# A change to a kernel

A Trainium2 kernel in Tile. Each change is traced through the code before it is run; then its result is given, and at the end why.

## The inputs

From the reference program:

~~~python
D_MODEL = 1024
BATCH = 1
SEQ = 256
DEPTH = 2
HEAD_DIM = 64
ROPE_DIM = HEAD_DIM // 4
ROPE_THETA = 500000.0
N_FOX_HEADS = 8
N_DSA_HEADS = 8
N_MOBA_HEADS = D_MODEL // HEAD_DIM
DSA_KV_RANK = 128
DSA_NOPE_DIM = HEAD_DIM - ROPE_DIM
DSA_V_DIM = HEAD_DIM
N_IDX_HEADS = 4
IDX_DIM = 64
DSA_TOPK_MAX = 256
MOBA_BLOCK = 256
MOBA_TOPB_MAX = 3
D_FF = 2816
CONV_WIDTH = 3
Q_BLOCK = 128
MOBA_Q_CHUNK = 16
EPS = 1e-6
N_EVEN = (DEPTH + 1) // 2
N_ODD = DEPTH // 2
FOX_WIDTH = N_FOX_HEADS * HEAD_DIM
DSA_WIDTH = N_DSA_HEADS * HEAD_DIM
EVEN_SIZES = (FOX_WIDTH, FOX_WIDTH, FOX_WIDTH, N_FOX_HEADS, DSA_WIDTH, DSA_KV_RANK, ROPE_DIM,
              N_IDX_HEADS * IDX_DIM, IDX_DIM, N_IDX_HEADS)
EVEN_IN_DIM = sum(EVEN_SIZES)
ODD_IN_DIM = 3 * N_MOBA_HEADS * HEAD_DIM
DEPTH_2 = 1
CHUNK = 64
QBLK = 128
P_DIM = 256
MLA_HEADS = 8
Q_LORA = 256
KV_LORA = 128
NOPE_D = 64
ROPE_D = 32
V_D = 64
ROPE_THETA_2 = 10000.0
ML_HEADS = 4
ML_HD = 128
ML_W = ML_HEADS * ML_HD
CONV_K = 4
def setup_inputs(seed=0):
    out = dict(first_inputs(seed))
    for name, value in second_inputs(seed + 1).items():
        if name != "x":
            out[name + "_2"] = value
    return out
def setup_inputs(seed=0):
    import zlib
    import numpy as np
    out = dict(_drawn_inputs(seed))
    spreads = {}
    factors = {'g_ckv': 4.686,
     'conv_b': 3.63,
     'q_norm_g_2': 3.416,
     'kv_norm_g_2': 2.883,
     'b_igate_2': 200.0,
     'b_router_group_2': 38.053,
     'b_router_expert_2': 15.023,
     'norm_ple_g_2': 68.219,
     'conv_b_2': 4.767,
     'mh_norm_g_2': 3.902,
     'ml_skip_2': 6.017,
     'norm_ffn_g_2': 3.465}
    for name, (base, spread) in spreads.items():
        noise = np.random.default_rng([zlib.crc32(name.encode()), seed]).standard_normal(out[name].shape)
        drawn = base * np.exp(spread * noise) if base else spread * noise
        out[name] = __import__('jax').numpy.asarray(drawn.astype(out[name].dtype))
    for name, factor in factors.items():
        out[name] = (out[name] * factor).astype(out[name].dtype)
    return out
~~~

## The kernel

This version passes the check below. Parts that the changes do not touch are left out, as marked.

~~~python
import math
from collections import deque
from contextlib import ExitStack
import numpy as np
import concourse.bass as bass
import concourse.tile as tile
from concourse import mybir
from concourse._compat import with_exitstack
F32 = mybir.dt.float32
F32R = mybir.dt.float32r
BF = mybir.dt.bfloat16
I32 = mybir.dt.int32
AF = mybir.ActivationFunctionType
OP = mybir.AluOpType
AX = mybir.AxisListType
PSUM = bass.MemoryType.PSUM
T = 256
D = 1024
KD = 8
# ... lines 20 to 34 left out
MOST = (1, 2, 1)
LEAD = (8.0, 4.0, 4.0)
SLACK = (0.0, 0.0, 0.0)
NXT = 2
HOLD = (1, 1, 0)
ABUF, LATE = 3, 1
# ... lines 41 to 46 stand in the diff
    WINDOW, BUSY = 3.413, 0.375
    TABLES = {"Exp": "e", "Ln": "l", "Silu": "s", "Tanh": "s", "Sin": "s"}
    def __init__(self):
        self.at = dict.fromkeys(("pe", "act", "dve", "pool", "sp", "dma"), 0.0)
        self.log, self.rings, self.gone = {}, {}, set()
        self.last = self.floor = 0.0
        self.table, self.off = "-", False
        self.duty = {}
    def now(self):
        return max(self.at["pe"], self.floor)
    @staticmethod
    def box(ap):
        st, n = ap.ap[0]
        st = max(st, 1)
        lo = ap.offset % st
        hi = lo + sum((c - 1) * abs(x) for x, c in ap.ap[1:]) + 1
        w = mybir.dt.size(ap.dtype)
        return ap.offset // st, ap.offset // st + n, lo * w, hi * w
# ... lines 65 to 67 left out
    def ready(self, ap, write=False, eng=None):
        p, q, lo, hi = self.box(ap)
        r = 0.0
        shared = ap.space == PSUM
        for (a, b, c, d), w, end, late, e in self.log.get(ap.tensor.name, ()):
# ... lines 73 to 75 left out
    def used(self, ap):
        return max((x[3] for x in self.log.get(ap.tensor.name, ())), default=0.0)
    def note(self, ap, write, end, late, eng):
        b = self.box(ap)
# ... lines 80 to 84 left out
    def born(self, key, bufs, ap):
        ring = self.rings.setdefault(key, [])
        if len(ring) >= bufs:
            t = max((x[3] for x in self.log.get(ring[-bufs], ())), default=0.0)
# ... lines 89 to 91 left out
    def cost(self, eng, what, outs, ins, func):
        n = max(self.size(x) for x in outs + ins)
        if eng == "pe":
            n = self.size(outs[0])
            if ins[0].dtype in (F32R, BF):
# ... lines 97 to 103 stand in the diff
            t = self.TABLES.get(func)
            c = (0.027 if ins[0].space == PSUM else 0.045) + n * 0.887e-3 + 0.1 * (len(ins) - 1) + 0.09 * (len(outs) - 1)
            if t and self.table not in t:
                self.table = t[0]
                c += 1.28
            return c
        if eng == "dve":
            mild = what in ("tensor_scalar", "tensor_copy") and all(x.space != PSUM for x in outs + ins)
# ... lines 112 to 114 left out
    def issue(self, eng, what, outs, ins, func=None):
        for x in outs + ins:
# ... lines 117 to 120 left out
        s = max([self.at[eng]] + [self.ready(x, False, eng) for x in ins] + [self.ready(x, True, eng) for x in outs])
        if eng == "sp":
            self.at["sp"] = s + 0.45
            n = math.prod(c for _, c in outs[0].ap) * 4
            end = max(s + 1.2, self.at["dma"]) + n / 2 ** 20 * 2.91
            self.at["dma"] = end
            late = end + 0.5
        else:
            c = self.cost(eng, what, outs, ins, func)
            if eng == "pe":
                w = int(s / self.WINDOW)
                self.duty[w] = self.duty.get(w, 0.0) + c
                if self.duty.get(w - 1, 0.0) < self.BUSY * self.WINDOW:
# ... lines 134 to 136 left out
            self.at[eng] = end
# ... lines 138 to 140 left out
        for x in outs:
            self.note(x, True, end, late, eng)
class Watched:
    PARTS = {"tensor": "pe", "vector": "dve", "scalar": "act", "gpsimd": "pool", "sync": "sp"}
    def __init__(self, real, clock, name=None):
        self.real, self.clock, self.name = real, clock, name
        if name is None:
            for k, v in self.PARTS.items():
                setattr(self, k, Watched(getattr(real, k), clock, v))
    def tile(self, shape, dt, tag, name, bufs):
        t = self.real.tile(shape, dt, tag=tag, name=name, bufs=bufs)
        self.clock.born((self.name, tag), bufs, t)
        return t
    def __getattr__(self, k):
        f = getattr(self.real, k)
        if self.name is None:
            return f
        def call(*a, **kw):
            aps = [x for x in a if isinstance(x, bass.AP)] + [v for n, v in kw.items()
                                                             if isinstance(v, bass.AP) and n != "accum_out"]
            outs = aps[:1] + [kw[n] for n in ("accum_out",) if n in kw]
            self.clock.issue("sp" if k == "dma_start" else self.name, k, outs, aps[1:],
# ... lines 163 to 165 left out
class Weights:
    def __init__(self, nc, pool, slots):
        self.nc, self.pool = nc, pool
        self.free = deque(f"slot{i}" for i in range(slots))
        self.limit = slots
        self.specs, self.tiles, self.tags = [], {}, {}
        self.loaded = 0
        self.units, self.refs, self.taken = [], {}, 0
        self.parted = [0, 0]
# ... lines 175 to 180 stand in the diff
        self.extra = pool.tile([128, SW], F32R, tag="extra", name="extra", bufs=1)
        self.turns = [0, 0]
    def slot(self, load):
# ... lines 184 to 190 stand in the diff
            self.specs[i](t)
            self.tiles[i] = t
            self.loaded += 1
    def get(self, i):
        return self.tiles[i]
    def done(self, i):
        del self.tiles[i]
        self.free.append(self.tags.pop(i))
        self.pump()
    def hold(self, name, shape=(128, SW), dt=F32):
        tag = self.free.popleft()
# ... lines 202 to 205 left out
    def drop(self, *names):
        for n in names:
            self.free.append(self.held.pop(n))
        self.pump()
    def unit(self, *pieces):
        self.units.append(pieces)
        for s, _, _ in pieces:
            self.refs[s] = self.refs.get(s, 0) + 1
        return len(self.units) - 1
    def buffer(self, part, u):
        n = self.ahead + 3 - part
# ... lines 217 to 219 left out
        return self.pool.tile([128, 1024], F32R, tag=("whi", "wlo")[part], name=("wh", "wl")[part] + str(u), bufs=n - 1)
    def lend(self, *tags):
        self.free.extend(tags)
        self.limit += len(tags)
# ... lines 224 to 226 left out
    def high(self, u):
# ... lines 228 to 231 left out
        for s, src, dst in self.units[u]:
            self.nc.scalar.activation(dst(hi), src(self.tiles[s]), AF.Copy)
        self.pairs[u] = hi, None
    def low(self, u):
# ... lines 236 to 240 left out
        for s, src, dst in self.units[u]:
            x, y, z = src(self.tiles[s]), dst(hi).bitcast(F32), dst(lo)
            n = x.shape[1]
            cut = n * (8 - self.eighths) // 8
            if cut:
                self.nc.vector.tensor_tensor(z[:, :cut], x[:, :cut], y[:, :cut], op=OP.subtract)
            if cut < n:
                self.nc.gpsimd.tensor_tensor(z[:, cut:], x[:, cut:], y[:, cut:], op=OP.subtract)
            self.refs[s] -= 1
        self.pairs[u] = hi, lo
        for s in {s for s, _, _ in self.units[u]}:
            if not self.refs[s]:
                self.done(s)
    def prepare(self, clock, upto=None):
        ahead = self.ahead + self.more
        for part, n in ((0, self.taken + ahead + 1), (1, self.taken + ahead)):
            while self.parted[part] <= min(n, len(self.units) - 1):
                k = self.parted[part]
                if upto is None or k > upto:
                    if any(s not in self.tiles for s, _, _ in self.units[k]) or (part and k not in self.pairs):
                        break
                    if max(clock.ready(self.tiles[s]) for s, _, _ in self.units[k]) > clock.now() + EARLY[self.phase]:
                        break
                (self.high, self.low)[part](k)
                self.parted[part] += 1
                if self.once and k != upto:
                    break
    def force(self, part, u):
        while self.parted[part] <= u:
# ... lines 270 to 275 left out
def kc(t, k, c):
    return t[:, :k * c].rearrange("p (k c) -> p k c", k=k)
@with_exitstack
def tile_two_blocks(ctx: ExitStack, tc: tile.TileContext, a: dict, out: bass.AP):
# ... lines 280 to 282 left out
    sb = Watched(ctx.enter_context(tc.tile_pool(name="sb", bufs=1)), clk, "sb")
    ps = Watched(ctx.enter_context(tc.tile_pool(name="ps", bufs=1, space=PSUM)), clk, "ps")
    def st(shape, dt=F32, tag=None, name=None, bufs=1):
        return sb.tile(list(shape), dt, tag=tag or name, name=name or tag, bufs=bufs)
# ... lines 287 to 295 left out
    def mm(o, l, r, start, stop):
        nc.tensor.matmul(o, l, r, start=start, stop=stop, skip_group_check=True)
    def turn(o, x, n=128):
        nc.tensor.transpose(o, x, ident[:n, :n])
    def tt(o, x, y, op=OP.mult, eng=None):
        (eng or nc.vector).tensor_tensor(o, x, y, op=op)
    def ts(o, x, s1, s2, op0, op1=None):
        if op1 is None:
            nc.vector.tensor_scalar(o, x, s1, None, op0=op0)
        else:
            nc.vector.tensor_scalar(o, x, s1, s2, op0=op0, op1=op1)
    def stt(o, x, s, y, op0, op1):
        nc.vector.scalar_tensor_tensor(o, x, s, y, op0=op0, op1=op1)
    def act(o, x, f, **k):
        nc.scalar.activation(o, x, f, **k)
    def flat(ap, *pairs):
        return bass.AP(tensor=ap.tensor, offset=ap.offset, ap=[list(p) for p in pairs])
    NS = 14
    W = Weights(nc, sb, NS)
# ... lines 315 to 318 left out
    def go(g):
        v = g.gi_frame.f_locals
        x = next((v[k] for k in ("kt", "i", "h", "j", "k", "m") if isinstance(v.get(k), int)), "")
        p = PRI[lay[0]].get(f"{g.__name__}{x}", PRI[lay[0]].get(g.__name__, 0))
        n = next((i for i, e in enumerate(side) if e[2] > p), len(side))
# ... lines 324 to 335 left out
    def tick(most=None, lead=None):
        n = 0
        most = most or MOST[lay[0]]
# ... lines 339 to 366 left out
    def claim(*names):
        while True:
            if names[0] == "P" or names[0][0] == "P":
                names = [("P", n) for n in range(len(probs))]
            for n in sorted(names, key=lambda n: freed.get(n, 0.0)):
                if n not in busy and freed.get(n, 0.0) <= clk.now() + SLACK[lay[0]]:
# ... lines 373 to 375 left out
    BK = [("bank", n) for n in range(4)]
    def free(*names):
# ... lines 378 to 380 left out
    def at_misc():
        while clk.used(last_misc[0]) > clk.now() + SLACK[lay[0]]:
            yield LATER
    def await_(name):
        while name not in state:
            pause()
    def drain():
        while side or waiting:
            pause()
    def finish(g):
        while any(e[0] is g for e in side):
            pause()
    def cols(w, *ranges):
        n = sum(c1 - c0 for c0, c1 in ranges)
        def load(t):
            v = kc(t, KD, n)
            o = 0
            for c0, c1 in ranges:
                nc.sync.dma_start(v[:, :, o:o + c1 - c0], w[:, c0:c1].rearrange("(k p) c -> p k c", p=128))
                o += c1 - c0
        return W.slot(load), n
    def mtile(*parts):
        return W.unit(*[(s, lambda t, w=w, c0=c0, n=n: kc(t, KD, w)[:, :, c0:c0 + n],
                         lambda h, o=o, n=n: kc(h, KD, 128)[:, :, o:o + n]) for (s, w), c0, n, o in parts])
    def vtiles(sl, c0):
        s, w = sl
        return [W.unit((s, lambda t, q=q: kc(t, KD, w)[:, 4 * q:4 * q + 4, c0:c0 + 256],
                        lambda h: kc(h, 4, 256))) for q in range(2)]
    def rows2(w, r0):
        def load(t):
            nc.sync.dma_start(kc(t, 2, 1024), w[r0:r0 + 256, :].rearrange("(k p) c -> p k c", p=128))
        return W.slot(load)
    def rowtile(s, j):
        return W.unit((s, lambda t, j=j: t[:, 1024 * j:1024 * j + 1024], lambda h: h[:, :]))
    def raw(*parts):
        def load(t):
            for c0, n, src in parts:
                nc.sync.dma_start(t[:, c0:c0 + n] if len(src.shape) == 2 else kc(t[:, c0:], src.shape[1], src.shape[2]),
                                  src)
        return W.slot(load)
# ... lines 421 to 426 left out
    def ffn_order(ups, down):
        n = 0
        for j in range(NJ):
            ups(j)
            while j > 1 and n < j and j < NJ - 2 - LATE:
                down(n)
                n += 1
        while n < NJ:
            down(n)
            n += 1
    def ffn_units(l):
        wu, wd = a["w_up"][l], a["w_down"][l]
        sl = []
        for i in range(NJ // 2):
            sl.append((cols(wu, (256 * i, 256 * i + 256)), cols(wu, (FF + 256 * i, FF + 256 * i + 256)),
                       rows2(wd, 256 * i)))
        us = [[None] * 3 for _ in range(NJ)]
        def ups(j):
            sg, su, _ = sl[j // 2]
            us[j][0] = mtile((sg, 128 * (j % 2), 128, 0))
# ... lines 447 to 459 left out
    def fox_units(i):
        sq = cols(w0, (256 * i, 256 * i + 256))
        sk = cols(w0, (512 + 256 * i, 768 + 256 * i))
        for j in range(2):
            PL["fqk"].append((mtile((sq, 128 * j, 128, 0)), mtile((sk, 128 * j, 128, 0))))
# ... lines 465 to 467 left out
    for i, g in enumerate(ORDER0):
# ... lines 469 to 478 left out
    PL["wo0"] = dense_units(a["w_out_even"][0], D)
# ... lines 480 to 483 left out
    for i in range(4):
        sq = cols(w1, (256 * i, 256 * i + 256))
        sk = cols(w1, (1024 + 256 * i, 1280 + 256 * i))
        for j in range(2):
            PL["mqk"].append((mtile((sq, 128 * j, 128, 0)), mtile((sk, 128 * j, 128, 0))))
    PL["wo1"] = dense_units(a["w_out_odd"][0], D)
# ... lines 490 to 492 left out
    for g in ORDER:
# ... lines 494 to 500 left out
            qkv = [a[f"w_m{c}_2"][0].rearrange("h d e -> d h e") for c in "qkv"]
            s_ukv2 = raw((0, 1024, a["w_ukv_2"][0]), (1024, 512, qkv[0]), (1536, 512, qkv[1]))
            s_uq2 = raw((0, 1536, a["w_uq_2"][0].rearrange("(k p) c -> p k c", p=128)), (1536, 512, qkv[2]))
        else:
            us, c0 = (PL["xm"], 416) if g == "x" else (PL["z"], 928)
# ... lines 506 to 532 stand in the diff
    ml = W.hold("ml", (128, KD, T), F32R)
    V = W.hold("V")
    aP, aPT, aQ, aR, a1 = (W.hold(n) for n in ("aP", "aPT", "aQ", "aR", "a1"))
    W.limit = NS - 9
    ident = st([128, 128], name="ident")
    nc.gpsimd.memset(ident, 0.0)
    nc.gpsimd.affine_select(ident, ident, pattern=[[-1, 128]], compare_op=OP.not_equal, fill=1.0, base=0,
                            channel_multiplier=1)
    pvec, turns = {}, []
    def load_vecs(vs, name, eng=nc.sync):
        n = sum(r for _, _, r in vs)
        rws = st([128, 128], name=name + "r", tag=("ah", "ah", "al", "al", "c2")[len(turns)], bufs=(ABUF, ABUF, ABUF, ABUF, 2)[len(turns)])
# ... lines 545 to 550 left out
        def go(b):
            turn(b[:, :n], rws[:n, :], n)
# ... lines 553 to 557 left out
    posi = st([128, 4], I32, name="posi")
    for i, nm in enumerate(("positions", "positions_2")):
# ... lines 560 to 587 left out
    identb = st([128, 128], BF, name="identb")
    nc.vector.tensor_copy(identb, ident)
    ones = st([128, 128], name="ones")
    nc.vector.memset(ones, 1.0)
    cmask = st([128, 128], BF, name="cmask")
    nc.vector.memset(cmask, 0.0)
    kmask = st([128, 128], BF, name="kmask")
    nc.vector.memset(kmask, 0.0)
    nc.vector.memset(kmask[0:64, 64:128], NEG)
    smask = st([128, 128], BF, name="smask")
    nc.vector.memset(smask, 0.0)
    nc.gpsimd.affine_select(cmask, cmask, pattern=[[-1, 128]], compare_op=OP.is_ge, fill=NEG, base=0,
                            channel_multiplier=1)
    nc.gpsimd.affine_select(smask, smask, pattern=[[1, 128]], compare_op=OP.is_ge, fill=NEG, base=0,
                            channel_multiplier=-1)
# ... lines 603 to 605 left out
    nc.vector.tensor_copy(P2, ident[:, None, 0:64].to_broadcast([128, 2, 64]))
    E1 = st([128, 2, 64], name="E1")
    nc.vector.memset(E1, 0.0)
    nc.vector.tensor_copy(E1[:, :, 0:16], ident[:, None, 64:80].to_broadcast([128, 2, 16]))
    tri = wideJ[:, 288:544].rearrange("p (a c) -> p a c", a=2)
    nc.gpsimd.memset(tri, 1.0)
    nc.gpsimd.affine_select(tri[:, 0], tri[:, 0], pattern=[[1, 128]], compare_op=OP.is_ge, fill=0.0, base=0,
                            channel_multiplier=-1)
    cum = tri.rearrange("p a c -> p (a c)")
    slots = st([128, 128], name="slots")
    nc.gpsimd.iota(slots, pattern=[[1, 128]], base=1, channel_multiplier=0, allow_small_or_imprecise_dtypes=True)
    prio = st([128, 32], name="prio")
    nc.gpsimd.iota(prio, pattern=[[-1, 32]], base=64, channel_multiplier=0, allow_small_or_imprecise_dtypes=True)
# ... lines 619 to 621 left out
    for i, f in enumerate(list(f1) + list(f2)):
# ... lines 623 to 636 left out
    for sh in (20, 10, 0):
        per = 2 * math.pi * 2 ** sh
        gp.tensor_scalar(nrd, ang, 1.0 / per, MAGIC, op0=OP.mult, op1=OP.add)
        gp.tensor_scalar(nrd, nrd, MAGIC, None, op0=OP.subtract)
        c1 = cut(per, 12)
        c2 = cut(per - c1, 12)
        for part in (c1, c2, per - c1 - c2):
            gp.tensor_scalar(npr, nrd, part, None, op0=OP.mult)
            gp.tensor_tensor(ang, ang, npr, op=OP.subtract)
# ... lines 646 to 656 left out
    def turn_tabs(i):
        b = bank(7)
        for q in range(2):
            for c in range(2):
                turn(b[:, 256 * q + 128 * c:256 * q + 128 * c + 128], wide[:, 2 * i + q, c])
        act(tabs_of[i], halves_of(b), AF.Copy)
    def make_tabs():
        ts(nrd, ang, -1.0, None, OP.mult)
        tt(nrd, nrd, ang, OP.min)
        ts(nrd, nrd, math.pi / 2, None, OP.add)
# ... lines 667 to 669 left out
        for q in range(2):
            for c in range(2):
                wv = wide[:, q, c].rearrange("p (a b e) -> p a b e", a=2, b=8)
# ... lines 673 to 683 left out
    X = st([128, KD, T], name="X")
# ... lines 685 to 687 left out
    rt = st([128, 2], name="rt")
# ... lines 689 to 728 left out
    class Sums:
# ... lines 730 to 732 left out
        def add(self, k, n=2, src=None):
# ... lines 734 to 763 left out
        def done(self):
            self.flush(len(self.left))
            return self.bank[:, 0:2 * self.w].rearrange("p (c w) -> p c w", c=2)
# ... lines 767 to 796 left out
        while n in busy:
# ... lines 798 to 826 left out
    def rope_bank(b, dst, m=128, n=2, p0=0, p1=128, R=None, C=Cr, S=Sr):
        r = yield from claim(("rope", 0), ("rope", 1))
        own = None
        if callable(b):
            own = yield from claim(*BK)
# ... lines 832 to 910 left out
    def out_proj(us, pair_done, mixed):
# ... lines 912 to 921 left out
        own = None
        for u in us[:2]:
            W.pairs[u] = W.take(u, clk)
        W.more = 2 + room
        W.once = ONCE
        while any(left for _, _, left in begun):
            if not own and len(side) <= SIDE[lay[0]] and not waiting and W.parted[1] > us[4 + room]:
                own = next((n for n in BK[2:] if n not in busy and freed.get(n, 0.0) <= clk.now()), None)
# ... lines 930 to 933 left out
            for b, un, left in begun:
                if W.parted[1] <= un[-1]:
                    continue
                ws = [W.pairs[u] for u in un]
# ... lines 938 to 954 left out
        W.more, W.once = 0, False
# ... lines 956 to 960 left out
        e, W.eighths = W.eighths, LASTS
# ... lines 962 to 984 left out
        W.eighths = e
# ... lines 986 to 993 left out
    def ffn(l, us, norm, pair_done, limit_after):
        acc = [bank(i) for i in range(4)]
        ready = {}
        def gate(j, b):
# ... lines 998 to 1008 left out
            ah = st([128, T], F32R, tag="ah", name="ah", bufs=ABUF)
            al = st([128, T], F32R, tag="al", name="al", bufs=ABUF)
# ... lines 1011 to 1022 left out
        def down_part(j, w, m):
            h, l_ = w
            ah, al = ready[j]
# ... lines 1026 to 1182 left out
        log_sigmoid(lfox, x, st([128, 2, 8], name="ge"))
        yield
        yield from fox_rows()
    def fox_rows():
# ... lines 1187 to 1193 left out
        for i in range(4):
            o, sgn = (0, 8.0) if i < 2 else (2, -8.0)
# ... lines 1196 to 1220 left out
    W.eighths = 3
# ... lines 1222 to 1315 left out
    W.eighths = SHARE[2]
# ... lines 1317 to 1384 left out
    W.limit = NS - 9
    W.eighths = SHARE[3]
# ... lines 1387 to 1470 left out
        log_sigmoid(lf, gf, st([128, 2, 4], name="gt"))
# ... lines 1472 to 1517 left out
    def mla(i):
        while i > 1 and ("scored", 2, i - 2) not in state:
            yield LATER
        wq = W.get(s_uq2)[:, 0:1536].rearrange("p (k c) -> p k c", k=2)
# ... lines 1522 to 1581 left out
    def lstm_outputs(j):
# ... lines 1583 to 1596 left out
        tt(rs, rs, d, eng=nc.gpsimd)
# ... lines 1598 to 1615 left out
        tt(ml[:, k], o, mh[:, k].bitcast(F32), OP.subtract)
        for i in range(2):
            state.add(("mixed", 2, 4 + 2 * j + i))
    def gate_tiles(j):
        hs = slice(2 * j, 2 * j + 2)
# ... lines 1621 to 1635 left out
    W.limit = NS
# ... lines 1637 to 1670 left out
    def mixed2():
        moe["lg"] = bank(4)
        moe["hh"] = sb.tile([128, 2, D], F32R, tag="xh", name="hh", bufs=1)
        moe["hl"] = sb.tile([128, 2, D], F32R, tag="xl", name="hl", bufs=1)
    def to_moe(k):
        while k > 2 and ("moe", k - 4) not in state:
# ... lines 1677 to 1679 left out
        if k < KD - 2:
            act(x[:, 0], X[:, k], AF.Identity, scale=col("norm_ffn", k))
        else:
            ts(x[:, 0], X[:, k], col("norm_ffn", k), None, OP.mult)
        ts(x[:, 1], X[:, k + 1], col("norm_ffn", k + 1), None, OP.mult)
# ... lines 1685 to 1690 left out
        for c in range(2):
            for i in range(2):
                turn(p[:, c, 128 * i:128 * i + 128], x[:, i, 128 * c:128 * c + 128])
# ... lines 1694 to 1699 left out
        act(hi, v, AF.Copy)
        tt(lo, v, hi.bitcast(F32), OP.subtract)
# ... lines 1702 to 1710 left out
    cnt = st([128, 2, 32], BF, name="cnt")
    trib = st([128, 2, 128], BF, tag="P2", name="trib")
    nc.gpsimd.tensor_copy(trib, tri)
    place = st([128, 2, 32], name="place")
    def turned_p():
        pv = W.get(s_p)[:, 0:512].rearrange("p (c d) -> p c d", c=2)
        p = halves_of(spare())
        for k in range(2):
            for c in range(2):
                turn(p[:, k, 128 * c:128 * c + 128], pv[:, c, 128 * k:128 * k + 128])
        h = st([128, 2, T], tag="sqb", name="pT")
        act(h, p, AF.Copy)
        W.done(s_p)
        return h
    def embed(m, p):
        b = halves_of(spare())
        w = kc(W.get(s_ple), 2, 1024)
        for i in range(2):
            for k in range(2):
                mm(b[:, i], w[:, k, 128 * (m + i):128 * (m + i) + 128], p[:, k], i + k == 0, k == 1)
        act(PW[:, m:m + 2], b, AF.Copy, scale=0.5)
        if m == 6:
            W.done(s_ple)
# ... lines 1734 to 1743 left out
    total = sums.done()[:, :, 0]
    next(final)
    rsqrt(rt, total, D, 2)
    acc = [halves_of(bank(i)) for i in range(3)]
    def residual(k):
        mm(acc[k // 2][:, k % 2], ident, X[:, k], k % 2 == 0, False)
    for k in range(4):
        residual(k)
# ... lines 1752 to 1757 stand in the diff
    g4 = lg[:, :, 0:4]
    nc.vector.tensor_reduce(gmx, g4, axis=AX.X, op=OP.max)
    tt(og, g4, gmx[:, :, None].to_broadcast([128, 2, 4]), OP.is_equal)
    tt(og, og, prio[:, None, 0:4].to_broadcast([128, 2, 4]))
    nc.vector.tensor_reduce(pm, og, axis=AX.X, op=OP.max)
    tt(og, og, pm[:, :, None].to_broadcast([128, 2, 4]), OP.not_equal)
    stt(el.rearrange("p c (g e) -> p c g e", g=4), og[:, :, :, None].to_broadcast([128, 2, 4, 8]), -1e30,
# ... lines 1765 to 1767 left out
    nc.vector.tensor_copy(two[:, :, 0:2], top[:, :, 0:2])
    for c in range(2):
        nc.vector.match_replace(el2[:, c], two[:, c], el[:, c], -3e38)
    ts(cnt, el2, -2e38, None, OP.is_lt)
    p = bank(7)
# ... lines 1773 to 1791 stand in the diff
        x = XG[g, f0 // 4][:, f0 % 4:f0 % 4 + 2]
        p = halves_of(spare())
        for i in range(2):
            f = slice(128 * (f0 + i), 128 * (f0 + i) + 128)
            for c in range(2):
                mm(p[:, i], hh[:, c, f], DG[g][:, c], i + c == 0, False)
                mm(p[:, i], hl[:, c, f], DG[g][:, c], False, c == 1)
        if f0 % 4:
            act(x, p, AF.Copy)
        else:
            nc.vector.tensor_copy(x, p)
    dispatch(0)
# ... lines 1804 to 1814 stand in the diff
        tt(e4, g4, gmx[:, :, None].to_broadcast([128, 2, 4]), OP.subtract)
        tt(el, el, top[:, :, 0:1].to_broadcast([128, 2, 32]), OP.subtract)
        act(e4, e4, AF.Exp)
        act(el, el, AF.Exp)
        nc.vector.tensor_reduce(gw, e4, axis=AX.X, op=OP.add)
        tt(wr, el, cnt)
        nc.vector.tensor_reduce(es, wr, axis=AX.X, op=OP.add)
        tt(gw, gw, es)
# ... lines 1823 to 1836 stand in the diff
        nc.vector.tensor_scalar(pc[:, :, 0:1], place[:, :, bass.ds(e, 1)], float(base), None, op0=OP.subtract)
        nc.vector.tensor_copy(pc[:, :, 1:2], wr[:, :, bass.ds(e, 1)])
        nc.vector.tensor_copy(pc[:, :, 2:3], rt[:, :, None])
        d = sb.tile([128, 2, 128], F32R, tag="sq", name="od", bufs=1)
        both = sb.tile([128, 2, T], F32R, tag="sqb", name="odt", bufs=1)
        dt, yh = both[:, 0], both[:, 1]
        tt(d, slots[:, None, :].to_broadcast([128, 2, 128]), pc[:, :, 0:1].to_broadcast([128, 2, 128]), OP.is_equal)
        for f in range(KD):
# ... lines 1845 to 1848 left out
            act(xo[:, f], p[:, 0:128], AF.Copy)
        p = bank(7)
        for c in range(2):
            turn(p[:, 128 * c:128 * c + 128], d[:, c].bitcast(F32))
        act(dt, p[:, 0:T], AF.Copy)
        for c in range(2):
            mm(p[:, 256:258], d[:, c].bitcast(F32), pc[:, c, 1:3], False, c == 1)
        ws = st([128, 2], name="ows")
        nc.vector.tensor_copy(ws, p[:, 256:258])
        b = bank(4)
        for n in range(4):
# ... lines 1860 to 1866 stand in the diff
        s = st([128, T], tag="sq", name="osg")
        act(s, b[:, 0:256], AF.Silu, scale=ws[:, 1:2])
        stt(s, s, ws[:, 0:1], b[:, 256:512], OP.mult, OP.mult)
        p = halves_of(bank(7))
        for k in range(2):
            turn(p[:, k, 0:128], s[:, 128 * k:128 * k + 128])
        at = st([128, 2, 128], tag="c2", name="oat", bufs=2)
# ... lines 1874 to 1880 stand in the diff
            o = os[n // 2][:, 256 * (n % 2):256 * (n % 2) + 256]
            yl = sb.tile([128, 256], F32R, tag="sq", name="oyl", bufs=1)
            act(yh, o, AF.Copy)
            tt(yl, o, yh.bitcast(F32), OP.subtract)
            for m in range(2):
# ... lines 1886 to 1916 stand in the diff
        stt(s, s, ws[:, 0:1], b[:, 256:512], OP.mult, OP.mult)
        return s
    def turn_gated(s):
        p = halves_of(spare())
        for k in range(2):
            turn(p[:, k, 0:128], s[:, 128 * k:128 * k + 128])
        at = st([128, 2, 128], tag="c2", name="at", bufs=2)
# ... lines 1924 to 1960 stand in the diff
    gather(0, 4)
    gather(0, 6)
    factors()
    acc.append(halves_of(bank(3)))
    for k in (6, 7):
        residual(k)
    Y = sb.tile([128, 2, D], F32R, tag="X", name="Y", bufs=1)
# ... lines 1968 to 1973 stand in the diff
    sg[0] = gated(0, b, DW[0][1])
    DW[1] = slot_weights(1)
    experts_up(1, 1, b2)
    gather(1, 0)
    at = turn_gated(sg[0])
# ... lines 1979 to 2025 stand in the diff
    W.eighths = 3
    xh = sb.tile([128, KD, T], F32R, tag="xh", name="xh", bufs=1)
    xl = sb.tile([128, KD, T], F32R, tag="xl", name="xl", bufs=1)
    sums = Sums(eng=nc.vector)
    def share(i, ks):
        h, l = W.pairs[gate[i]]
        o = b4[i // 2][:, i % 2]
        for k in ks:
            hv, lv = kc(h, KD, 128)[:, k], kc(l, KD, 128)[:, k]
            mm(o, hv, xh[:, k], k + i % 2 == 0, False)
            mm(o, hv, xl[:, k], False, False)
            mm(o, lv, xh[:, k], False, k == 7)
    def feeds(*ks):
        for k in ks:
            feed(k, col("norm_ple", k), acc[k // 2][:, k % 2])
# ... lines 2041 to 2055 stand in the diff
    W.force(1, gate[1])
    share(0, (1, 3))
    feeds(4, 6)
    share(1, (0, 2, 1, 3))
    feeds(5, 7)
# ... lines 2061 to 2074 left out
    X = st([128, KD, T], tag="X", name="X2")
    rb = st([128, T], tag="c1", name="rbt", bufs=2)
    def finish_tiles(m, n, b):
        while any(e[0] is norm for e in side):
# ... lines 2079 to 2082 left out
        stt(t, t, 1.0, PW[:, m:m + n], OP.add, OP.mult)
        x = X[:, m:m + n]
# ... lines 2085 to 2087 left out
        for i in range(n):
            if m == KD - 4 and i:
                nc.gpsimd.tensor_scalar(t[:, i], x[:, i], col("last", m + i), None, op0=OP.mult)
            elif i or m == KD - 1:
                ts(t[:, i], x[:, i], col("last", m + i), None, OP.mult)
            else:
                act(t[:, i], x[:, i], AF.Identity, scale=col("last", m + i))
        if m < KD - 1:
            yield t
            while "end" in busy:
                yield LATER
        else:
            rsqrt(rt, sums.done()[:, :, 0], D, 2)
# ... lines 2101 to 2103 left out
        for c in range(2):
            for i in range(n):
                f = 128 * (m % 2 + i)
                turn(p[:, c, f:f + 128], t[:, i, 128 * c:128 * c + 128])
    W.taken, W.more = gate[1], 2
# ... lines 2109 to 2123 left out
    o = W.hold("out", (128, 2, D))
    for j in range(2):
        for c in range(2):
            act(o[:, c, 512 * j:512 * j + 256], turned[2 * j][:, c], AF.Identity, scale=rt[:, c:c + 1])
            ts(o[:, c, 512 * j + 256:512 * j + 512], turned[2 * j + 1][:, c], rt[:, c:c + 1], None, OP.mult)
            f = slice(512 * j, 512 * j + 512)
# ... lines 2130 to 2136 left out
def kernel(**inputs):
# ... lines 2138 to 2145 left out
    out = nc.dram_tensor("out_0_dram", (1, T, D), F32, kind="ExternalOutput").ap()
# ... lines 2147 to 2150 left out
~~~

## The check

Each version is built for the chip and then run in the instruction-level simulator with its race detector on. The run must end, and the outputs must be finite and agree with the reference within bounds. A version can fail by a data race, a semaphore race, a deadlock, NaN or inf, wrong values, a read of memory that it has not written, or a refusal by the build. The simulator fills memory that was never written with NaN and refuses most reads of bytes that still belong to an earlier tile. Tile gives a tile its slot at its first write; tiles of one tag take their slots in the order in which the code first writes them, while other ready work may be reordered; a deadlock over slots is found when the kernel is built.

## Change 1, to the kernel above

~~~diff
--- before.py
+++ after.py
@@ -41,6 +41,9 @@
 XX = 0
 LASTS = 0
 ORD = 0, 2, 1, 3, 4, 6, 5, 7
+FIXED, LONG = 8, 8
+UNITS = [(2 * i, 2) for i in range((FIXED + LONG) // 2)] + [(e, 4) for e in range(FIXED + LONG, 32, 4)]
+NU = len(UNITS)
 _DBG = None
 class Clock:
     LATE = {"pe": 0.2, "act": 0.15, "dve": 0.13, "pool": 0.2}
@@ -97,7 +100,7 @@
                 return (max(n, 64) * 0.417e-3 + 0.0023) * (4 if n < 256 and ins[0].dtype == F32R else 1)
             if what == "transpose":
                 return 0.109
-            if self.box(outs[0])[0] >= 64:
+            if self.box(outs[0])[0] >= 32:
                 return 0.03
             return max(0.096, n * 1.667e-3 + 0.0023)
         if eng == "act":
@@ -175,6 +178,7 @@
         self.pairs = {}
         self.ahead, self.more, self.once = 1, 0, False
         self.eighths = 0
+        self.known = 1 << 30
         self.held = {}
         self.phase = 0
         self.places = {}
@@ -184,7 +188,7 @@
         self.specs.append(load)
         return len(self.specs) - 1
     def pump(self):
-        while self.loaded < len(self.specs) and self.free and len(self.tiles) < self.limit:
+        while self.loaded < min(len(self.specs), self.known) and self.free and len(self.tiles) < self.limit:
             i = self.loaded
             self.tags[i] = self.free.popleft()
             t = self.pool.tile([128, SW], F32, tag=self.tags[i], name=f"w{i}", bufs=1)
@@ -506,27 +510,44 @@
             us += dense_units(w2[:, c0 + 128 * len(us):c0 + 128 * len(us) + 256], 256)
     PL["wo2"] = dense_units(a["w_o_2"][0], D)
     wg, wu, wd = (a[n][0] for n in ("w_gate_e_2", "w_up_e_2", "w_down_e_2"))
+    def of_unit(u):
+        return UNITS[u][0], UNITS[u][0] + UNITS[u][1]
     def expert_half(e, q):
         def load(t):
+            n = number(e)
             for i, w in enumerate((wg, wu)):
                 nc.sync.dma_start(t[:, 1024 * i:1024 * i + 1024],
-                                  w[e, 512 * q:512 * q + 512, :].rearrange("(p k) c -> p (k c)", k=4))
-        return W.slot(load)
+                                  w[bass.ds(n, 1), 512 * q:512 * q + 512, :].rearrange("o (p k) c -> p (o k c)", k=4))
+        return later(e, W.slot(load))
+    def expert_down(e):
+        def load(t):
+            n = number(e)
+            nc.sync.dma_start(kc(t, 2, 1024), wd[bass.ds(n, 1), :, :].rearrange("o (k p) c -> p (o k) c", p=128))
+        return later(e, W.slot(load))
+    def number(e):
+        if e < FIXED:
+            return e
+        return nc.real.values_load(numbers[0:1, e:e + 1], engines=(mybir.EngineType.SP,), min_val=0, max_val=31)
+    def later(e, i):
+        if e >= FIXED:
+            W.known = min(W.known, i)
+        return i
     EX, PLE = {}, 5
-    for p in range(17):
-        if p == PLE:
+    for u in range(NU + 1):
+        if u == PLE:
             s_p = raw((0, 512, a["p_2"][0, 0].rearrange("(c p) d -> p c d", p=128)))
             s_ple = rows2(a["w_ple_2"][0], 0)
-        if p == 15:
-            for e in range(2):
-                EX[28 + e, 2] = rows2(wd[28 + e], 0)
-        if p < 16:
+        downs = [e for e in range(*of_unit(u - 1))] if u else []
+        if u == NU - 1:
+            for e in downs:
+                EX[e, 2] = expert_down(e)
+        if u < NU:
             for q in range(2):
-                for e in range(2):
-                    EX[2 * p + e, q] = expert_half(2 * p + e, q)
-        if 0 < p < 15 or p == 16:
-            for e in range(2):
-                EX[2 * p - 2 + e, 2] = rows2(wd[2 * p - 2 + e], 0)
+                for e in range(*of_unit(u)):
+                    EX[e, q] = expert_half(e, q)
+        if u != NU - 1:
+            for e in downs:
+                EX[e, 2] = expert_down(e)
     PL["gate"] = dense_units(a["w_ple_gate_2"][0], D)
     xtok = W.hold("xtok", (128, 2, D + 8))[:, :, 0:D]
     mh = W.hold("mh", (128, KD, T), F32R)
@@ -1752,6 +1773,18 @@
     W.lend("extra", "more0", "more1")
     hh, hl = moe["hh"], moe["hl"]
     dbg("X5", X)
+    ORD_ = 32 - FIXED
+    small = [st([128, 64], tag=n, name=n + "2") for n in ("cmask", "smask", "kmask", "identb")]
+    lens, own, key = (small[0][:ORD_, i:j] for i, j in ((0, 33), (33, 35), (35, 37)))
+    perm, keys = (small[1][:ORD_, i:i + ORD_] for i in (0, 32))
+    caps, over = (small[2][0:1, i:i + 32] for i in (0, 32))
+    plan, numbers = small[3][0:1, 0:32], small[3][0:1, 32:64].bitcast(I32)
+    for i, sgn in enumerate((-1, 1)):
+        nc.gpsimd.iota(own[:, i:i + 1], pattern=[[0, 1]], base=64 - FIXED if sgn < 0 else FIXED, channel_multiplier=sgn,
+                       allow_small_or_imprecise_dtypes=True)
+    nc.gpsimd.memset(caps[:, :FIXED + LONG], 64.0)
+    nc.gpsimd.memset(caps[:, FIXED + LONG:], 32.0)
+    nc.gpsimd.iota(plan, pattern=[[1, 32]], base=0, channel_multiplier=0, allow_small_or_imprecise_dtypes=True)
     W.drop("mh", "ml")
     for c in range(2):
         stt(lg[:, c], moe["lg"][:, 36 * c:36 * c + 36], rt[:, c:c + 1], brt, OP.mult, OP.add)
@@ -1773,19 +1806,59 @@
     mm(p[:, 0:32], trib[:, 0], cnt[:, 0], True, True)
     mm(p[:, 32:64], trib[:, 1], cnt[:, 0], False, False)
     mm(p[:, 32:64], trib[:, 0], cnt[:, 1], False, True)
+    for c in range(2):
+        mm(p[:ORD_, 64:96], trib[:, 1, :ORD_], cnt[:, c], False, c == 1)
+    for c in range(2):
+        mm(p[:ORD_, 96:97], cnt[:, c, FIXED:], trib[:, 1, 0:1], False, c == 1)
     for k in (4, 5):
         residual(k)
     tt(place, p[:, 0:64].rearrange("p (c e) -> p c e", c=2), cnt)
+    nc.vector.tensor_copy(lens, p[:ORD_, 64:97])
     DG, XG = {}, {}
     turns_ = [0, (5, 6, 7)]
     def spare():
         turns_[0] += 1
         return bank(turns_[1][turns_[0] % len(turns_[1])])
+    def ranks():
+        stt(keys, lens[:, FIXED:32], 32.0, prio[:ORD_, FIXED:32], OP.mult, OP.add)
+        stt(key[:, 0:1], lens[:, 32:33], 32.0, own[:, 0:1], OP.mult, OP.add)
+        ts(keys, keys, key[:, 0:1], None, OP.is_ge)
+        nc.vector.tensor_reduce(key[:, 1:2], keys, axis=AX.X, op=OP.add)
+        ts(perm, slots[:ORD_, :ORD_], key[:, 1:2], None, OP.is_equal)
+    def order_of_use():
+        p = spare()
+        mm(p[0:1, 0:ORD_], own[:, 1:2], perm, True, True)
+        mm(p[0:1, ORD_:2 * ORD_], lens[:, 32:33], perm, False, True)
+        nc.vector.tensor_copy(plan[:, FIXED:32], p[0:1, 0:ORD_])
+        nc.vector.tensor_copy(numbers, plan)
+        W.known = 1 << 30
+        nc.vector.tensor_copy(over[:, :FIXED], lens[0:1, :FIXED])
+        nc.vector.tensor_copy(over[:, FIXED:32], p[0:1, ORD_:2 * ORD_])
+        tt(over, over, caps, OP.subtract)
+        nc.vector.tensor_reduce(most, over, axis=AX.X, op=OP.max)
+        ts(most, most, 0.0, None, OP.max)
+        nc.vector.tensor_copy(mosti, most)
+    def in_order(x):
+        t = st([ORD_, T], tag="c2", name="xo", bufs=2)
+        p = spare()
+        for c in range(2):
+            turn(p[:ORD_, 128 * c:128 * c + 128], x[:, c, FIXED:32])
+        act(t, p[:ORD_, 0:T], AF.Copy)
+        for c in range(2):
+            mm(p[:, 256 + ORD_ * c:256 + ORD_ * c + ORD_], t[:, 128 * c:128 * c + 128], perm, c == 0, True)
+        nc.vector.tensor_copy(x[:, :, FIXED:32], p[:, 256:256 + 2 * ORD_].rearrange("p (c e) -> p c e", c=2))
     def dispatch(g):
-        d = st([128, 2, 4, 64], F32R, tag=("sq", "sqa")[g % 2], name="disp")
-        tt(d, slots[:, None, None, 0:64].to_broadcast([128, 2, 4, 64]),
-           place[:, :, 4 * g:4 * g + 4, None].to_broadcast([128, 2, 4, 64]), OP.is_equal)
-        DG[g] = d.rearrange("p c e s -> p c (e s)")
+        d = st([128, 2, T], F32R, tag=("sq", "sqa")[g % 2], name="disp")
+        for i in range(2):
+            e, n = UNITS[2 * g + i]
+            if i and n == UNITS[2 * g][1]:
+                break
+            k = n * (2 if n == UNITS[2 * g + 1][1] else 1)
+            w = 128 // n
+            tt(d[:, :, 128 * i:128 * i + k * w].rearrange("p c (e s) -> p c e s", e=k),
+               slots[:, None, None, 0:w].to_broadcast([128, 2, k, w]),
+               place[:, :, e:e + k, None].to_broadcast([128, 2, k, w]), OP.is_equal)
+        DG[g] = d
     def gather(g, f0):
         if f0 % 4 == 0:
             XG[g, f0 // 4] = st([128, 4, T], tag="whi", name="xg", bufs=W.ahead + 2)
@@ -1804,11 +1877,12 @@
     next(final, None)
     gather(0, 0)
     gather(0, 2)
+    ranks()
     e4 = st([128, 2, 4], name="e4")
     gw = st([128, 2], name="gw")
     es = st([128, 2], name="es")
     wr = st([128, 2, 32], name="wr")
-    wq = st([128, 2, 16, 3], name="wq")
+    wq = st([128, 2, NU, 5], name="wq")
     most = st([1, 1], name="most")
     mosti = st([1, 1], I32, name="mosti")
     def factors():
@@ -1823,14 +1897,16 @@
         nc.vector.reciprocal(gw, gw)
         tt(gw, gw, rt)
         tt(wr, wr, gw[:, :, None].to_broadcast([128, 2, 32]))
-        nc.vector.tensor_copy(wq[:, :, :, 0:2], wr.rearrange("p c (q e) -> p c q e", e=2))
-        nc.vector.tensor_copy(wq[:, :, :, 2:3], rt[:, :, None, None].to_broadcast([128, 2, 16, 1]))
-        p = spare()
-        for c in range(2):
-            mm(p[0:1, 0:32], trib[:, 1, 0:1], cnt[:, c], c == 0, c == 1)
-        nc.vector.tensor_reduce(most, p[0:1, 0:32], axis=AX.X, op=OP.max)
-        nc.vector.tensor_copy(mosti, most)
+        nc.vector.tensor_copy(wq[:, :, :, 4:5], rt[:, :, None, None].to_broadcast([128, 2, NU, 1]))
+        n = FIXED // 2
+        nc.vector.tensor_copy(wq[:, :, 0:n, 2:4], wr[:, :, 0:FIXED].rearrange("p c (q e) -> p c q e", e=2))
+    def factors_in_order():
+        in_order(wr)
+        n, m = FIXED // 2, (FIXED + LONG) // 2
+        nc.vector.tensor_copy(wq[:, :, n:m, 2:4], wr[:, :, FIXED:FIXED + LONG].rearrange("p c (q e) -> p c q e", e=2))
+        nc.vector.tensor_copy(wq[:, :, m:NU, 0:4], wr[:, :, FIXED + LONG:32].rearrange("p c (q e) -> p c q e", e=4))
     def one_expert(e, base):
+        no = nc.real.values_load(numbers[0:1, bass.ds(e, 1)], engines=(mybir.EngineType.SP,), min_val=0, max_val=31)
         xo, wv = (sb.tile([128, D], F32, tag="wlo", name=f"ox{i}", bufs=W.ahead + 1) for i in range(2))
         xo = xo.rearrange("p (k s) -> p k s", k=KD)
         pc = st([128, 2, 3], name="pc")
@@ -1860,7 +1936,7 @@
             v = kc(wv, 2, 512)
             for i, w in enumerate((wg, wu)):
                 nc.sync.dma_start(v[:, :, 256 * i:256 * i + 256],
-                                  w[bass.ds(e, 1), 512 * (n // 2):512 * (n // 2) + 512, :].rearrange(
+                                  w[bass.ds(no, 1), 512 * (n // 2):512 * (n // 2) + 512, :].rearrange(
                                       "o (p k) c -> p (o k) c", k=4)[:, 2 * (n % 2):2 * (n % 2) + 2])
             for k in range(2):
                 mm(b, xo[:, 2 * n + k], v[:, k], n + k == 0, n + k == 4)
@@ -1874,7 +1950,7 @@
         act(at, p[:, :, 0:128], AF.Copy)
         os = [bank(5), bank(6)]
         for k in range(2):
-            nc.sync.dma_start(wv, wd[bass.ds(e, 1), 128 * k:128 * k + 128, :].rearrange("o p c -> p (o c)"))
+            nc.sync.dma_start(wv, wd[bass.ds(no, 1), 128 * k:128 * k + 128, :].rearrange("o p c -> p (o c)"))
             for n in range(2):
                 mm(os[n], at[:, k], wv[:, 512 * n:512 * n + 512], k == 0, k == 1)
         for n in range(4):
@@ -1886,31 +1962,35 @@
                 c = slice(128 * m, 128 * m + 128)
                 mm(acc[n][:, m], yh[:, c], dt, False, False)
                 mm(acc[n][:, m], yl[:, c], dt, False, False)
-    def slot_weights(q):
-        d = DG[q // 2]
-        s0 = 128 * (q % 2)
+    def slot_weights(u):
+        d = DG[u // 2]
+        s0 = 128 * (u % 2)
+        n = UNITS[u][1]
+        w = 128 // n
         p = spare()
         for c in range(2):
             turn(p[:, 128 * c:128 * c + 128], d[:, c, s0:s0 + 128].bitcast(F32))
         for c in range(2):
-            mm(p[:, 256:259], d[:, c, s0:s0 + 128].bitcast(F32), wq[:, c, q], False, c == 1)
-        dt = st([128, T], F32R, tag=("ah", "al")[q % 2], name="dt", bufs=ABUF)
+            mm(p[:, 256:257 + n], d[:, c, s0:s0 + 128].bitcast(F32), wq[:, c, u, 4 - n:5], False, c == 1)
+        dt = st([128, T], F32R, tag=("ah", "al")[u % 2], name="dt", bufs=ABUF)
         act(dt, p[:, 0:T], AF.Copy)
         ws = st([128, 2], name="ws", bufs=2)
-        nc.vector.tensor_copy(ws[:, 1:2], p[:, 258:259])
-        for e in range(2):
-            nc.vector.tensor_copy(ws[64 * e:64 * e + 64, 0:1], p[64 * e:64 * e + 64, 256 + e:257 + e])
+        nc.vector.tensor_copy(ws[:, 1:2], p[:, 256 + n:257 + n])
+        for e in range(n):
+            nc.vector.tensor_copy(ws[w * e:w * e + w, 0:1], p[w * e:w * e + w, 256 + e:257 + e])
         return dt, ws
-    def experts_up(q, half, b):
-        x = XG[q // 2, half]
-        w = [W.get(EX[2 * q + e, half])[:, 0:2048].rearrange("p (i k c) -> p k i c", i=2, k=4) for e in range(2)]
+    def experts_up(u, half, b):
+        x = XG[u // 2, half]
+        es = range(*of_unit(u))
+        v = 128 // len(es)
+        w = [W.get(EX[e, half])[:, 0:2048].rearrange("p (i k c) -> p k i c", i=2, k=4) for e in es]
         o = b.rearrange("p (i c) -> p i c", i=2)
         for k in range(4):
-            for e in range(2):
-                s0 = 128 * (q % 2) + 64 * e
-                mm(o[64 * e:64 * e + 64], x[:, k, s0:s0 + 64], w[e][:, k], half + k == 0, half + k == 4)
-        for e in range(2):
-            W.done(EX[2 * q + e, half])
+            for i in range(len(es)):
+                s0 = 128 * (u % 2) + v * i
+                mm(o[v * i:v * i + v], x[:, k, s0:s0 + v], w[i][:, k], half + k == 0, half + k == 4)
+        for e in es:
+            W.done(EX[e, half])
     def gated(q, b, ws):
         s = st([128, T], tag="c1", name="sg", bufs=2)
         act(s, b[:, 0:256], AF.Silu, scale=ws[:, 1:2])
@@ -1924,37 +2004,40 @@
         act(at, p[:, :, 0:128], AF.Copy)
         return at
     YS = {}
-    def experts_down(q, at):
-        YS[q] = yh, yl = Y[:, q % 2], st([128, D], F32R, tag="wlo", name="yl", bufs=W.ahead + 1)
-        w = [kc(W.get(EX[2 * q + e, 2]), 2, 1024) for e in range(2)]
+    def experts_down(u, at):
+        YS[u] = yh, yl = Y[:, u % 2], st([128, D], F32R, tag="wlo", name="yl", bufs=W.ahead + 1)
+        es = range(*of_unit(u))
+        v = 128 // len(es)
+        w = [kc(W.get(EX[e, 2]), 2, 1024) for e in es]
         os = spare(), spare()
         for n, o in enumerate(os):
             for k in range(2):
-                for e in range(2):
-                    r = slice(64 * e, 64 * e + 64)
-                    mm(o[r], at[:, k, r], w[e][:, k, 512 * n:512 * n + 512], k == 0, k == 1)
+                for i in range(len(es)):
+                    r = slice(v * i, v * i + v)
+                    mm(o[r], at[:, k, r], w[i][:, k, 512 * n:512 * n + 512], k == 0, k == 1)
         for n, o in enumerate(os):
             s0 = slice(512 * n, 512 * n + 512)
             act(yh[:, s0], o, AF.Copy)
             tt(yl[:, s0], o, yh[:, s0].bitcast(F32), OP.subtract)
-        for e in range(2):
-            W.done(EX[2 * q + e, 2])
+        for e in es:
+            W.done(EX[e, 2])
     def combine(q, m0=0, m1=KD):
         yh, yl = YS[q]
         for m in range(m0, m1):
             c = slice(128 * m, 128 * m + 128)
             o = acc[m // 2][:, m % 2]
             mm(o, yh[:, c], DW[q][0], False, False)
-            mm(o, yl[:, c], DW[q][0], False, q == 15)
+            mm(o, yl[:, c], DW[q][0], False, q == NU - 1)
     DW = {}
     sg = {}
     def overflow():
         longest = nc.values_load(mosti, min_val=0, max_val=T)
         clk.off = True
-        with tc.If(longest > 64):
-            with tc.For_i(0, 32, 1) as e:
-                for base in (64, 192):
-                    one_expert(e, base)
+        with tc.If(longest > 0):
+            for e0, e1, bases in ((0, FIXED + LONG, (64, 192)), (FIXED + LONG, 32, (32, 160))):
+                with tc.For_i(e0, e1, 1) as e:
+                    for base in bases:
+                        one_expert(e, base)
         clk.off = False
     b = bank(4)
     experts_up(0, 0, b)
@@ -1968,6 +2051,7 @@
     experts_up(0, 1, b)
     b2 = bank(5)
     turns_[1] = 6, 7
+    order_of_use()
     DW[0] = slot_weights(0)
     experts_up(1, 0, b2)
     dispatch(1)
@@ -1979,47 +2063,49 @@
     sg[1] = gated(1, b2, DW[1][1])
     turns_[1] = 5, 6, 7
     gather(1, 2)
+    in_order(place)
     experts_down(0, at)
     gather(1, 4)
     gather(1, 6)
+    factors_in_order()
     combine(0)
     overflow()
-    for q in range(2, 15):
-        if q % 2 == 0 and q < 14:
-            dispatch(q // 2 + 1)
+    for u in range(2, NU - 1):
+        if u % 2 == 0 and u < NU - 2:
+            dispatch(u // 2 + 1)
         b = bank(4)
-        if q == PLE:
+        if u == PLE:
             W.limit -= 1
-        at = turn_gated(sg[q - 1])
-        experts_up(q, 0, b)
-        experts_up(q, 1, b)
-        if q == PLE:
+        at = turn_gated(sg[u - 1])
+        experts_up(u, 0, b)
+        experts_up(u, 1, b)
+        if u == PLE:
             PW = W.hold("PW", (128, KD, T))
             p = turned_p()
-        if PLE < q < PLE + 5:
-            embed(2 * (q - PLE - 1), p)
-        if q > 2:
-            sg[q] = gated(q, b, DW[q][1])
-        if q < 14:
-            gather(q // 2 + 1, 4 * (q % 2))
-        experts_down(q - 1, at)
-        if q == 2:
+        if PLE < u < PLE + 5:
+            embed(2 * (u - PLE - 1), p)
+        if u > 2:
+            sg[u] = gated(u, b, DW[u][1])
+        if u < NU - 2:
+            gather(u // 2 + 1, 4 * (u % 2))
+        experts_down(u - 1, at)
+        if u == 2:
             DW[2] = slot_weights(2)
             sg[2] = gated(2, b, DW[2][1])
-        DW[q + 1] = slot_weights(q + 1)
-        if q > 2:
-            combine(q - 2, 0, 4)
-        if q < 14:
-            gather(q // 2 + 1, 4 * (q % 2) + 2)
-        if q > 2:
-            combine(q - 2, 4, 8)
-    at = turn_gated(sg[14])
-    combine(13)
-    experts_down(14, at)
+        DW[u + 1] = slot_weights(u + 1)
+        if u > 2:
+            combine(u - 2, 0, 4)
+        if u < NU - 2:
+            gather(u // 2 + 1, 4 * (u % 2) + 2)
+        if u > 2:
+            combine(u - 2, 4, 8)
+    at = turn_gated(sg[NU - 2])
+    combine(NU - 3)
+    experts_down(NU - 2, at)
     b = bank(4)
-    experts_up(15, 0, b)
-    experts_up(15, 1, b)
-    combine(14)
+    experts_up(NU - 1, 0, b)
+    experts_up(NU - 1, 1, b)
+    combine(NU - 2)
     gate = PL["gate"]
     for i in range(2, KD):
         W.places[gate[i]] = W.hold(f"gate{i}", (128, 2, 1024), F32R)
@@ -2041,15 +2127,15 @@
     def cast(i):
         W.force(0, gate[i])
         W.force(1, gate[i])
-    sg[15] = gated(15, b, DW[15][1])
-    at = turn_gated(sg[15])
-    experts_down(15, at)
+    sg[NU - 1] = gated(NU - 1, b, DW[NU - 1][1])
+    at = turn_gated(sg[NU - 1])
+    experts_down(NU - 1, at)
     b4 = [halves_of(bank(4))]
-    combine(15, 0, 4)
+    combine(NU - 1, 0, 4)
     W.force(0, gate[0])
     feeds(0, 2)
     W.force(1, gate[0])
-    combine(15, 4, 8)
+    combine(NU - 1, 4, 8)
     share(0, (0, 2))
     feeds(1, 3)
     W.force(0, gate[1])
~~~

### Trace

**Step 1. Hunks in order.**
- Constants: `UNITS`, `NU`. Pairs (0,2)…(14,2), then (16,4),(20,4),(24,4),(28,4), so `NU` = 12.
- `cost`: the cheap matmul threshold drops from partition 64 to 32; clock model only.
- `Weights.known` caps `pump`.
- Expert loads: `bass.ds(n, 1)` with `n` from `values_load` for positions ≥ 8; spec order per unit.
- Four [128,64] F32 tiles on tags `cmask`, `smask`, `kmask`, `identb`.
- Bank 7: counts in columns 64:97.
- `ranks`, `order_of_use`, `in_order`, and `dispatch` with 64 or 32 slots per expert.
- `wq` becomes [128,2,12,5]; `most` moves to `order_of_use`.
- `one_expert` reads `numbers`; `slot_weights`, `experts_up`, `experts_down` take two or four experts.
- Overflow runs two loops; the main sequence runs to `NU`.

**Step 2. Loads and `known`.** Spec order: u=0 gives halves of 0,1; u=1 halves of 2,3, then downs 0,1; u=2 halves 4,5, downs 2,3; u=3 halves 6,7, downs 4,5; u=4 halves of 8,9, where `W.known = min(W.known, i)` stops the pump. Does anything needed before `order_of_use()` sit behind that index? Only `experts_up(0, …)` precedes it, which uses experts 0 and 1. `W.known = 1 << 30` is set there, and `experts_up(1, 0, b2)` calls `W.done`, which pumps. So `number(e)` is traced after `nc.vector.tensor_copy(numbers, plan)`, and Tile orders the SP read after that write. That write depends on PE and DVE work needing only weights already loaded, so no cycle arises.

**Step 3. Slot consumption with quads.** At u=8: halves q0 of 16..19, q1 of 16..19, downs 14,15. Consumption is `experts_up(8,0)`, `experts_up(8,1)`, `experts_down(7)`: the same order. At u=11 the spec order is downs of unit 10, halves of unit 11; the tail does `experts_down(NU - 2, at)`, then `experts_up(NU - 1, …)`, again equal. Four tiles at once, with `s_ple` live until u=9, need five slots.
Do six `W.hold(f"gate{i}")` still find tags? Four downs and four gate loads are outstanding then, of 14+3 slots, with `PW` held: 17−8−1 = 8, six needed. Whether other holds survive there is in left-out lines; `mh` and `ml` are dropped in the printed line.

**Step 4. Count matmuls.** `mm(p[:, 0:32], …, True, True)` clears the bits of the whole bank on all quadrants (the Trainium skill's PSUM page: the zero region is the bank times written quadrants). Columns 64:96 with start False on c=0 therefore overwrite, c=1 adds; column 96 likewise. No uncleared column is met. `trib[:, 1]` is all ones, because the affine select touches only `tri[:, 0]`. So `lens[p,0:32]` holds all counts and `lens[p,32]` that of expert 8+p.

**Step 5. Rank.** `own[:,0]` = 56−p; `prio[:, 8+j]` = 64−8−j = 56−j. They agree at p=j, and span 33..56, less than 32 wide, so ties break uniquely. `is_ge` and sum give ranks 1..24; `slots` starts at 1, so `perm` is a one-hot [24,24] matrix. `lens` ends at 33, `own` 35, `key` 37, `keys` 56: inside 64 columns. Each is written before it is read: `own` by iota, `lens` by the copy, `key[:,0]` by stt.

**Step 6. `order_of_use`.** `own[:,1]` = 8+p times `perm` gives the expert at each position. The second matmul has start False on columns the first cleared: overwritten. `plan[0:8]` comes from iota 0..7, so `numbers` is full. `over` gets columns 0:8 and 8:32; `caps` is 64 for 16, 32 for 16. A clamp at 0 matches `min_val=0`. All operands start at partition 0, and GpSimd touches SBUF only.

**Step 7. `in_order`.** Transposes put [24,128] twice in columns 0:256; ACT copies to `t`. Then c=0 with start True clears bits, keeping data already copied; c=1 writes columns 280:304 with clear bits. Copy-back 256:304 matches [2,24]. Could the matmul collide with ACT's read of that bank? It consumes `t`, so it follows that activation.
`dispatch(1)`, experts 4..7, precedes `in_order(place)`; `dispatch(2)` follows it. Positions 0..7 are never permuted. `c2` order: `at`, `xo`, then `xo` after `experts_down(0, at)` has read `at`; two slots suffice.

**Step 8. Dispatch and gather.** g=0..3: k=4, w=64, all 256 columns; the i=1 trip breaks. g=4,5: k=8, w=32, 256 columns. u=2 dispatches 2, u=8 dispatches 5; u=9 gathers its second half. `sq` for g=2 replaces DG[0] after `slot_weights(1)`; `sqa` for g=3 at u=4 follows `slot_weights(3)` at u=2. No live tile is replaced.

**Step 9. Quadrant outputs.** Unit 8: outputs at partitions 0,32,64,96, K=128, 512 columns. The TensorE page allows column tiles at those four starts. `start` clears only the 32-partition quadrant, so neighbouring experts' sums stay. Row tiles are all full height, so the row-tile collision does not apply. Down matmuls use `at[:, k, r]` with the same starts.

**Step 10. `slot_weights`.** n=2 reads `wq` columns 2:5, n=4 reads 0:5. Units 0..3 and 4..7 write 2:4, units 8..11 write 0:4, column 4 all. Columns 0:2 of pair units stay unwritten and unread. `ws` is filled in 32- or 64-row parts, column 256+n carrying `rt`. `factors_in_order()` precedes `slot_weights(4)` at u=3.

**Step 11. Overflow.** Bases 64,192 cover ranks 65..320, bases 32,160 cover 33..288; both reach 256. `place` and `wr` are permuted by then, and weights use `numbers[e]`, so position and expert agree.

**Step 12. Reused tags and dynamic addresses.** 64 F32 and 128 BF are both 256 bytes. The masks' last uses are in left-out attention lines; the printed MoE part names none. `wq` grows 96 bytes. New dynamic sources now pass through `Clock.box` with `off` False; the lines at 117 to 120 are left out, so how a register offset fares there is not visible. The source rearrangements merge a size-1 `o`, as in `one_expert`; the DMA itself is the form already used there.

**Step 13. Weighing.** No printed fault was found. The riskiest new access is the SP read of `numbers` feeding weight DMAs, closed by `W.known = 1 << 30` coming after `nc.vector.tensor_copy(numbers, plan)`. Residual doubt lies in the build: dynamic offsets in the clock, slot counts, old masks. The forecast is a pass.

Verdict before the run: it passes the check (chance of passing: 77 in 100).

### Result

The version passed the check.

## Why change 1 passed

A near version read memory that it had not written, or went out of bounds:

~~~text
RuntimeError: Attempt to read data for psum tensor bank7_9389 (id: 292) accessed memory that's potentially conflicting with
  - bank7_9370 (line 154, id: 290)
~~~

From that version to this one:

~~~diff
--- before.py
+++ after.py
@@ -1846,5 +1846,5 @@
         act(t, p[:ORD_, 0:T], AF.Copy)
         for c in range(2):
-            mm(p[:, 256 + ORD_ * c:256 + ORD_ * c + ORD_], t[:, 128 * c:128 * c + 128], perm, False, True)
+            mm(p[:, 256 + ORD_ * c:256 + ORD_ * c + ORD_], t[:, 128 * c:128 * c + 128], perm, c == 0, True)
         nc.vector.tensor_copy(x[:, :, FIXED:32], p[:, 256:256 + 2 * ORD_].rearrange("p (c e) -> p c e", c=2))
     def dispatch(g):
~~~

The easiest place to break was `in_order`. `turn(p[:ORD_, 128 * c:128 * c + 128], …)` writes 24 partitions, so only the first 32-partition quadrant of the new bank tile. The next matmuls write `p[:, 256 + ORD_ * c:…]` on all 128 partitions. What keeps this right is `c == 0` as the start flag: the first matmul clears the written-bits of the bank in all four quadrants, so it overwrites columns 256:280, and the second, without start, finds columns 280:304 clear and overwrites too.

The near version differs only there, with `False`. Nothing in that tile then clears partitions 32 to 127, so a matmul there may add to what an earlier tile of the bank left. The message is such a read: `bank7_9389` conflicts with `bank7_9370`. It names neither the instruction nor the call, but the single differing line makes these matmuls the likely reader.

The rule is from the PSUM page: a start clears its bank only in the quadrants written. `slot_weights` may use `False` because its transposes fill all 128 partitions; in `order_of_use` both matmuls stay in quadrant 0.

On a chip. No chip run of this version is shown, and a pass in the simulator leaves that open.

The trace in hindsight. The forecast was right. Step 7 decided the real risk: "c=0 with start True clears bits" and columns 280:304 then overwrite. It stopped short of noting that the 24-row transposes reach one quadrant while the matmuls reach four, which is why that flag is indispensable; step 13 named the `numbers` read as riskiest instead. Step 3's slot count for the gate holds, and step 12's views on the clock and the old masks, rested on left-out lines; the pass settles them for this build and simulator run. Whether the overflow branch of step 11 was taken is not shown.

To carry over. When a fresh PSUM tile gets a transpose on few partitions and then a matmul on all of them, check that a start flag clears every 32-partition quadrant the matmul writes, not just those the transpose touched.
